# A change to a kernel

A Trainium2 kernel in raw Bass. Each change is traced through the code before it is run; then its result is given, and at the end why.

## The inputs

From the reference program:

~~~python
D_MODEL = 1024
BATCH = 1
SEQ = 256
DEPTH = 2
PLE_DIM = 256
N_MIXERS = 2
D_FF = 2816
FFN_HALF = 0.5
MLA_HEADS = 16
MLA_Q_RANK = 512
MLA_KV_RANK = 256
MLA_NOPE = 64
MLA_ROPE = 32
MLA_V = 64
ROPE_THETA = 10000.0
FOX_HEADS = 16
FOX_HEAD_DIM = 64
Q_BLOCK = 128
EPS = 1e-6
N_MLA_LAYERS = (DEPTH + N_MIXERS - 1) // N_MIXERS
N_FOX_LAYERS = DEPTH // N_MIXERS
DEPTH_2 = 1
BRANCH_W = D_MODEL // 2
POOL_WINDOWS = (2, 4, 8, 16)
N_POOL_GROUPS = len(POOL_WINDOWS)
POOL_GROUP_W = BRANCH_W // N_POOL_GROUPS
DILATED_GROUPS = ((128, 1), (512, 4), (2048, 16))
N_ATT_GROUPS = len(DILATED_GROUPS)
HEAD_DIM = 64
HEADS_PER_GROUP = BRANCH_W // HEAD_DIM
N_ATT_HEADS = N_ATT_GROUPS * HEADS_PER_GROUP
QKV_W = N_ATT_HEADS * HEAD_DIM
NUM_BUCKETS = 32
MAX_DISTANCE = 1024
IN_W = 2 * BRANCH_W + 3 * QKV_W + BRANCH_W + 2 * D_MODEL
RMS_EPS = 1e-6
NEG_INF = -1e30
_drawn_inputs = setup_inputs
def setup_inputs(seed=0):
    out = dict(first_inputs(seed))
    for name, value in second_inputs(seed + 1).items():
        if name != "x":
            out[name + "_2"] = value
    return out
def setup_inputs(seed=0):
    import zlib
    import numpy as np
    out = dict(_drawn_inputs(seed))
    spreads = {}
    factors = {'mla_g_q_lat': 3.292,
     'mla_g_qn': 3.404,
     'mla_g_kn': 3.43,
     'fox_g_qn': 3.068,
     'fox_g_kn': 2.706,
     'norm_gain_2': 3.971,
     'b_gate_2': 28.701,
     'rel_bias_2': 4.641,
     'pool_scale_2': 3.137}
    for name, (base, spread) in spreads.items():
        noise = np.random.default_rng([zlib.crc32(name.encode()), seed]).standard_normal(out[name].shape)
        drawn = base * np.exp(spread * noise) if base else spread * noise
        out[name] = __import__('jax').numpy.asarray(drawn.astype(out[name].dtype))
    for name, factor in factors.items():
        out[name] = (out[name] * factor).astype(out[name].dtype)
    return out
~~~

## The kernel

This version passes the check below. Parts that the changes do not touch are left out, as marked.

~~~python
from contextlib import ExitStack
import numpy as np
import concourse.bass as bass
from concourse import mybir
F32 = mybir.dt.float32
F32R = mybir.dt.float32r
BF16 = mybir.dt.bfloat16
I32 = mybir.dt.int32
ALU = mybir.AluOpType
ACT = mybir.ActivationFunctionType
AX = mybir.AxisListType.X
P = 128
S = 256
NT = S // P
D = 1024
DK = D // P
# ... lines 17 to 19 left out
H = 16
# ... lines 21 to 49 left out
def plan():
    sizes = {
# ... lines 52 to 56 left out
        "fox": (17, 9, (H, H, H, H + 3), (H, H, H, H + 3)),
# ... lines 58 to 61 left out
    order = [("n0", "norm"), ("f0", "ffn_t"), ("n1", "norm"), ("mla", "mla"), ("n2", "norm"),
             ("f1", "ffn_p"), ("n3", "norm"), ("p0", "ple"), ("n4", "norm"), ("f2", "ffn"), ("n5", "norm"),
             ("fox", "fox"), ("n6", "norm"), ("f3", "ffn_p"), ("n7", "norm"), ("p1", "ple"), ("n8", "norm"),
# ... lines 65 to 76 left out
def heads_at():
    before = {"mla": (1, 1, 1, 0), "fox": (0, 0, 0, 3), "b2": (0, 0, 0, 2)}
# ... lines 79 to 85 left out
PAIRS = H // 2
# ... lines 87 to 97 left out
def build(nc, I, out):
    with ExitStack() as ctx:
# ... lines 100 to 196 left out
        oh = x("oh", [P, DK, S], F32R)
# ... lines 198 to 201 left out
        ol = x("ol", [P, DK, S], F32R)
# ... lines 203 to 253 left out
        oh_done = sem("oh_done")
# ... lines 255 to 298 left out
        ol_done = sem("ol_done")
# ... lines 300 to 326 left out
        def columns(g):
            gm, gx = PLAN["mla"][0], PLAN["fox"][0]
# ... lines 329 to 347 left out
        def _(sp):
            def room(g, i=0):
                if g >= RING + 2:
                    sp.wait_ge(lo_done, g - RING - 1 + RING * i)
                elif g >= RING:
# ... lines 353 to 412 left out
            g = PLAN["fox"][0]
# ... lines 414 to 437 left out
        def rows_ready(eng, r, t):
            if r == 0:
                eng.wait_ge(x_in[t], 16)
            elif r in (4, 8):
                eng.wait_ge(h_added, NT * (r // 4 - 1) + t + 1)
            else:
                q = {1: PLAN["f0"][1] + 12, 2: PLAN["mla"][1] + 11 + H, 3: PLAN["f1"][1] + 12,
                     5: PLAN["f2"][1] + 12, 6: PLAN["fox"][1] + 8, 7: PLAN["f3"][1] + 12,
# ... lines 446 to 462 left out
        def of(j):
            return hn[:, j // 4, (j % 4) * S:(j % 4 + 1) * S]
        OH = {"mla": 0, "fox": 4, "b2": 4 + PAIRS}
        @block.tensor
        def _(pe):
# ... lines 468 to 482 left out
            def products(dst, hi, lo, rhs_h, rhs_l, first, last):
                pe.matmul(dst, hi, rhs_h, start=first, stop=False)
                pe.matmul(dst, hi, rhs_l, start=False, stop=False)
                return pe.matmul(dst, lo, rhs_h, start=False, stop=last)
            def tall_group(g, q, ah_, al_, k0, kts, n, first, last, x_wait=None):
                s = g % RING
                for k in range(kts):
# ... lines 490 to 492 left out
                    for t in range(NT):
                        mm = products(acc(q, t)[:, 0:n], ah_[:, k0 + k, t * P:(t + 1) * P],
                                      al_[:, k0 + k, t * P:(t + 1) * P],
                                      wh[:, s, k * n:(k + 1) * n], wl[:, s, k * n:(k + 1) * n],
                                      first and k == 0, last and k == kts - 1)
# ... lines 498 to 500 left out
            def wide_tile(g, q, t, ah_, al_, k0, first, last, between=None, x_wait=None):
                s = g % RING
                for k in range(2):
# ... lines 504 to 509 left out
                    st, en = first and k == 0, last and k == 1
# ... lines 511 to 578 left out
            def first_fill(name, r, g, q, n=512):
                ready = x_wait(name)
                for t in range(NT):
                    open_tile(q, t)
                    for k in range(DK):
# ... lines 584 to 588 left out
                        elif t == 0 and k % 4 == 0:
# ... lines 590 to 734 left out
            def o_high(k, first):
                wait_group(PLAN["mla"][0] + 10 + k // 2)
                pe.wait_ge(oh_done, OH["mla"] + k % 2 + 1)
                for n in range(2):
                    s, w = o_slot(k, n)
                    fill = PLAN["mla"][1] + 10 + H + n
                    if first:
                        open_tile(fill, 0)
                    pe.matmul(acc(fill, 0), xh[:, k, 0:P], wh[:, s, w], start=first, stop=False)
# ... lines 744 to 834 left out
            def ple(name, nname, r, after, r_after):
# ... lines 836 to 847 left out
                for t in range(NT):
                    for n in range(2):
                        open_tile(q + 2 + n, t)
                        for k in range(2):
# ... lines 852 to 854 left out
                            elif t + n + k == 3:
# ... lines 856 to 862 left out
            g, q, f, r = PLAN["fox"]
            hr = HEADS["fox"][1]
            def even(i):
                if i < PAIRS:
                    fill = q + fox_fill(1 if i < PAIRS // 2 else 4)
                    if i % (PAIRS // 2) == 0:
# ... lines 869 to 875 left out
                if 0 <= j < PAIRS:
                    fill = q + fox_fill(2 if j < PAIRS // 2 else 5)
                    if j % (PAIRS // 2) == 0:
# ... lines 879 to 895 left out
            def odd(i):
                if i < PAIRS:
# ... lines 898 to 910 left out
                if 0 <= j < PAIRS:
# ... lines 912 to 969 left out
            def o_rows(j, t):
                s = (g + 13 + j // 2) % RING
                if t == 0:
                    wait_group(g + 13 + j // 2)
                    pe.wait_ge(ol_done, j + 1)
                for n in range(2):
# ... lines 976 to 978 left out
                    mm = products(acc(q + 7 + n, t), oh[:, j, t * P:(t + 1) * P], ol[:, j, t * P:(t + 1) * P],
# ... lines 980 to 984 left out
            for n in range(FOX_REST, 2 * PAIRS + 3):
# ... lines 986 to 1164 left out
        def _(act):
            act.dma_start(ident[:, :], I["c_mats"][0]).then_inc(ident_in, 16)
            act.dma_start(gains[:, :], I["gains"]).then_inc(gains_in, 16)
            done = [2]
# ... lines 1169 to 1180 left out
            def split_half(n):
                g = done[0]
# ... lines 1183 to 1186 left out
                if n:
                    e.then_inc(hi_done, 1)
                    done[0] += 1
            def split_to(n):
                for g in range(done[0], min(n, NGROUPS)):
                    split(g)
                done[0] = max(done[0], min(n, NGROUPS))
            def split_halves():
                g = done[0]
# ... lines 1196 to 1201 left out
                done[0] += 1
# ... lines 1203 to 1216 left out
            def norm(name, r, before=None, gate=False):
                for t in range(NT):
# ... lines 1219 to 1226 left out
                    if r == 1 and t:
                        split_halves()
                        squares(r, 0)
                        split_to(done[0] + 1)
                        squares(r, 1)
                        continue
                    if r != 1 and t == (0 if r else NT - 1):
                        split_to(done[0] + 1)
# ... lines 1235 to 1239 left out
            def ffn(name, r):
# ... lines 1241 to 1270 left out
                done[0] = g0 + 2 * FCH + 2
# ... lines 1272 to 1392 left out
            def round_rows(fills):
                for b in range(4):
                    act.wait_ge(m_ready[b], fills[b] + 1)
                    t = b // 2
                    act.activation(xh[:, b % 2::2, t * P:(t + 1) * P], M[:, b, :].rearrange("p (k n) -> p k n", k=4),
                                   ACT.Copy).then_inc(oh_done, 1)
# ... lines 1399 to 1431 left out
            g, q, f, r = PLAN["fox"]
            split_to(g + 4)
            hf, hr = HEADS["fox"]
            def even(i):
                if i < PAIRS:
                    act.wait_ge(m_ready[0], hf[0] + 2 * i + 1)
                    act.activation(qTf[:, :], M[:, 0, 0:S], ACT.Copy, scale=headg[:, 2:3]).then_inc(m_read[0], 1)
                if 0 <= i - 2 < PAIRS:
                    j = i - 2
                    act.wait_ge(m_ready[3], hf[3] + 2 * j + 2)
                    act.activation(of(j), M[:, 3, 0:S], ACT.Copy).then_inc(m_read[3], 1)
            def odd(i):
                if 0 <= i - 2 < PAIRS:
                    j = i - 2
                    act.wait_ge(m_read[2], hr[2] + 2 * j + 2)
                    act.activation(oh[:, j, :], of(j), ACT.Copy).then_inc(oh_done, 1)
                j = i - 1
                if 0 <= j < PAIRS:
                    act.wait_ge(m_ready[3], hf[3] + 2 * j + 1)
                    act.activation(pTf[:, 1, :], M[:, 3, 0:3 * P], ACT.Copy).then_inc(m_read[3], 1)
                if i < PAIRS:
# ... lines 1453 to 1493 left out
            for n in range(FOX_REST, 2 * PAIRS + 4):
# ... lines 1495 to 1532 left out
            for c, (what, j) in enumerate(B2_CHUNKS):
                fill = q + B2_FILL[c]
                for k in range(2):
# ... lines 1536 to 1543 left out
                    if k == 1:
                        for t in range(NT):
# ... lines 1546 to 1549 left out
                            elif what in ("a_gate", "b_gp"):
# ... lines 1551 to 1553 left out
                            elif what == "g":
# ... lines 1555 to 1566 left out
                if c == 12:
                    pf = q + B2_YAT
                    for k in range(4):
                        act.wait_ge(acc_ready, pf + 1)
                        act.activation(yah[:, k, :], acc(pf, k // 2)[:, (k % 2) * S:(k % 2 + 1) * S], ACT.Copy,
                                       scale=gains[:, G_POOL + k:G_POOL + k + 1]).then_inc(oh_done, 1)
                if c == 14:
                    pf = q + B2_YBT
                    for b in range(2):
                        act.wait_ge(acc_ready, pf + 1)
                        act.activation(ybh[:, 2 * b:2 * b + 2, :], acc(pf, b).rearrange("p (k n) -> p k n", k=2),
                                       ACT.Copy).then_inc(oh_done, 1)
            split_to(g + 39)
            for b in range(4):
# ... lines 1581 to 1584 left out
                act.activation(zh[:, b % 2::2, t * P:(t + 1) * P], M[:, b, :].rearrange("p (k n) -> p k n", k=4),
                               ACT.Copy).then_inc(oh_done, 1)
# ... lines 1587 to 1597 left out
        def _(dve):
            done = [2]
# ... lines 1600 to 1604 left out
            def piece(k):
                w = slice(512 * (k % 4), 512 * (k % 4) + 512)
                dve.wait_ge(piece_hi, k + 1)
                dve.tensor_tensor(wl[:, k // 4, w], raw[:, k // 4, w], wh[:, k // 4, w].bitcast(F32), ALU.subtract)\
                   .then_inc(piece_lo, 1)
            def split(g, i=0):
                s, n = g % RING, columns(g)
                dve.wait_ge(hi_done, g - 1 + RING * i)
                dve.tensor_tensor(wl[:, s, 0:n], raw[:, s, 0:n], wh[:, s, 0:n].bitcast(F32), ALU.subtract)\
                   .then_inc(lo_done, 1)
            def split_quarter(n):
                g = done[0]
                s, w = g % RING, slice(n * GC // 4, (n + 1) * GC // 4)
                dve.wait_ge(hi_done, g - 1)
                e = dve.tensor_tensor(wl[:, s, w], raw[:, s, w], wh[:, s, w].bitcast(F32), ALU.subtract)
                if n == 3:
                    e.then_inc(lo_done, 1)
                    done[0] += 1
            def split_half(n):
                g = done[0]
                s, w = g % RING, slice(n * GC // 2, (n + 1) * GC // 2)
                dve.wait_ge(hi_done, g - 1)
                e = dve.tensor_tensor(wl[:, s, w], raw[:, s, w], wh[:, s, w].bitcast(F32), ALU.subtract)
                if n:
                    e.then_inc(lo_done, 1)
                    done[0] += 1
            def split_to(n):
                for g in range(done[0], min(n, NGROUPS)):
                    split(g)
                done[0] = max(done[0], min(n, NGROUPS))
            def split_halves():
                g = done[0]
                s = g % RING
                for n in range(2):
# ... lines 1639 to 1641 left out
                    dve.tensor_tensor(wl[:, s, w], raw[:, s, w], wh[:, s, w].bitcast(F32), ALU.subtract)\
                       .then_inc((lo_half, lo_done)[n], 1)
                done[0] += 1
            def rest_x(name, r, t, k, n):
                dve.wait_ge(xh_done, NT * DK * r + n + 1)
                c = NORM_GAIN[r] + k
                dve.scalar_tensor_tensor(x_cols(xl, r, k, t), turned(r, k, t), gains[:, c:c + 1],
                                         x_cols(xh, r, k, t).bitcast(F32),
                                         ALU.mult, ALU.subtract).then_inc(m_read[place(r, k, t)[0]], 1)
# ... lines 1651 to 1711 left out
            def next_norm(name, r, q, g, scale, more=1):
# ... lines 1713 to 1723 left out
                for t in range(NT):
                    residual(q, g, scale, t)
                    if t and more == 2:
                        split_to(done[0] + more)
                    rest(name, r, t)
                if more == 1:
                    split_to(done[0] + more)
            def ffn(name, r, after):
# ... lines 1732 to 1740 left out
                def rest_a(c, i=0):
                    b = c % 2
                    dve.wait_ge(ah_done, base + c + 1 + 2 * i)
                    dve.tensor_tensor(al[:, bass.ds(i * 4 + 2 * c, 2), :], pair(M[:, b, :]),
                                      ah[:, bass.ds(i * 4 + 2 * c, 2), :].bitcast(F32), ALU.subtract)\
# ... lines 1746 to 1761 left out
                done[0] = g0 + 2 * FCH + 2
                split_to(g0 + 2 * FCH + 3)
                rest_a(FCH - 1)
                if name in ("f1", "f3"):
                    dve.wait_ge(ph_done, 1 if name == "f1" else 2)
                    dve.tensor_tensor(pl[:, :, :], pair(M[:, 2, :]), ph[:, :, :].bitcast(F32), ALU.subtract)\
# ... lines 1768 to 1789 left out
            def rest_latents(ks):
                for k in ks:
# ... lines 1792 to 1794 left out
                    e = dve.scalar_tensor_tensor(ll[:, k, :], M[:, k // 2, (k % 2) * S:(k % 2 + 1) * S],
                                                 gains[:, c:c + 1], lh[:, k, :].bitcast(F32),
                                                 ALU.mult, ALU.subtract)
                    if k % 2:
                        e.then_inc(m_read[k // 2], 1)
            def rotate(eng, x1, x2, table, tmp, ln):
                for n, (x, c) in enumerate(((x1, 0), (x2, 1), (x1, 2), (x2, 3))):
                    ln(eng.tensor_tensor(tmp[n], x, table[c], ALU.mult))
                ln(eng.tensor_tensor(x1, tmp[0], tmp[1], ALU.subtract))
# ... lines 1804 to 1818 left out
            def sum_queries(c, t):
                dve.wait_ge(heads_sq, 2 * NT * c + NT + t + 1)
                dve.tensor_reduce(hss[:, t, 8 * c:8 * c + 8], heads3(sqb[:, t, 768 * c:768 * c + 768], DQ),
                                  AX, ALU.add).then_inc(heads_ss, 1)
            def scale_keys(c, t):
                dve.wait_ge(heads_rstd, 2 * NT * c + t + 1)
                kv = heads3(kn[:, t, :], DQ)[:, 8 * c:8 * c + 8]
                by = hrs[:, 2 + t, 8 * c:8 * c + 8].unsqueeze(2)
                dve.tensor_tensor(kv[:, :, 0:NOPE], kv[:, :, 0:NOPE], by.to_broadcast([P, 8, NOPE]), ALU.mult)
                dve.tensor_tensor(kv[:, :, NOPE:DQ], kpe[:, t, :].unsqueeze(1).to_broadcast([P, 8, ROPE]),
                                  by.to_broadcast([P, 8, ROPE]), ALU.mult).then_inc(heads_ready, 1)
# ... lines 1830 to 1842 left out
                                  ALU.mult).then_inc(acc_read[fill % 2], 1)
            keys_values(0, 0)
            rest_latents(range(4))
            keys_values(0, 1)
            split_to(g + 8)
            for t in range(NT):
                sum_keys(0, t)
            queries(0)
            split_to(g + 9)
            dve.wait_ge(acc_read[q % 2], acc_reads(q))
            for t in range(NT):
                rotate(dve, kpe[:, t, 0:16], kpe[:, t, 16:32], [tab[:, 1, t, c, :] for c in range(4)],
                       [kpr[:, 0, 0:16], kpr[:, 0, 16:32], kpr[:, 1, 0:16], kpr[:, 1, 16:32]], link)
            queries(1)
            for t in range(NT):
                sum_queries(0, t)
            keys_values(1, 0)
            split_to(g + 10)
            keys_values(1, 1)
            for t in range(NT):
                scale_keys(0, t)
            queries(2)
            split_to(g + 11)
            queries(3)
            def heads():
                f, r = HEADS["mla"]
                sq = PLAN["mla"][1] + S_FILL
                def copy_keys(i):
                    tb, tn = i % 2, i // 2
                    dve.wait_ge(m_ready[tb], f[tb] + tn + 1)
                    if i >= 2:
                        dve.wait_ge(acc_ready, sq + i - 1)
                    dve.wait_ge(m_read[tb], r[tb] + 2 * tn + 1)
                    dve.tensor_scalar(qkT[0:DQ, i % 2, S:2 * S], M[0:DQ, tb, S:2 * S],
                                      headg[0:DQ, 1:2], None, ALU.mult).then_inc(m_read[tb], 1)
                def maxima(j):
                    dve.wait_ge(acc_ready, sq + j + 1)
                    sc = acc(sq + j, 0)
                    mx = mxp[:, j % 2, :]
                    dve.tensor_reduce(mx[:, 0:1], sc[:, 0:P], AX, ALU.max, negate=True)
                    link(dve.tensor_reduce(mx[:, 1:2], sc[:, P:3 * P], AX, ALU.max, negate=True))
                    if j % 8 == 0:
                        dve.wait_ge(heads_rstd, 2 * NT * (j // 8) + 2 * NT)
                    dve.tensor_tensor(nmx[:, :, j], mx, hrs[:, 0:NT, j], ALU.mult).then_inc(max_done, 1)
                def copy_turned(j):
                    dve.wait_ge(m_ready[2], f[2] + j + 1)
                    if j >= 2:
                        dve.wait_ge(m_ready[3], f[3] + j - 1)
                    dve.tensor_copy(pT[:, j % 2, :], M[:, 2, 0:3 * P]).then_inc(m_read[2], 1)
                    dve.wait_ge(acc_read[(sq + j) % 2], acc_reads(sq + j))
                    dve.reciprocal(rin[:, :, j:j + 1], rs[:, :, j:j + 1]).then_inc(rin_done, 1)
                def outputs(j):
                    dve.wait_ge(m_ready[3], f[3] + j + 1)
                    dve.wait_ge(rin_done, j + 1)
                    dve.tensor_tensor(hn[:, :, j * HD:(j + 1) * HD],
                                      M[:, 3, 0:2 * HD].rearrange("p (t d) -> p t d", t=NT),
                                      rin[:, :, j:j + 1].to_broadcast([P, NT, HD]), ALU.mult)\
                       .then_inc(m_read[3], 1)
                def step(i):
                    if 0 <= i - 1 < H:
                        maxima(i - 1)
                    if i < H:
                        copy_keys(i)
                    if 0 <= i - 2 < H:
                        copy_turned(i - 2)
                    if 0 <= i - 3 < H:
                        outputs(i - 3)
                def begin():
                    copy_keys(0)
                    copy_keys(1)
                    sum_keys(1, 0)
                    maxima(0)
                    copy_keys(2)
                    maxima(1)
                    sum_keys(1, 1)
                    copy_keys(3)
                    maxima(2)
                    copy_turned(0)
                    copy_keys(4)
                    maxima(3)
# ... lines 1923 to 1936 stand in the diff
                    t = b // 2
                    dve.wait_ge(oh_done, done + b + 1)
                    dve.tensor_tensor(xl[:, b % 2::2, t * P:(t + 1) * P],
                                      M[:, b, :].rearrange("p (k n) -> p k n", k=4),
                                      xh[:, b % 2::2, t * P:(t + 1) * P].bitcast(F32), ALU.subtract)\
                       .then_inc(m_read[b], 1)
            def matrix_out(g, q, r, nname):
                residual(q, g + 3, 1.0, 0)
                split_to(g + 6)
                rest(nname, r, 0)
                residual(q, g + 3, 1.0, 1)
                split_to(done[0] + 1)
                rest(nname, r, 1)
            first = done[0]
            begin, step = heads()
            begin()
            for i in range(6, H + 3):
                if i == H + 2:
                    rest_rows(OH["mla"], range(1))
# ... lines 1956 to 1963 stand in the diff
            def ple(name, nname, r, after):
                g, q, _, _ = PLAN[name]
                def embed(t, n, between=None):
                    fill = q + 2 + n
                    if t == 0:
                        dve.wait_ge(acc_ready, fill + 1)
                    elif n == 0:
                        dve.wait_ge(proj_ready, 1 if name == "p0" else 2)
                    else:
                        dve.wait_ge(w_used, g + 5)
                    dve.wait_ge(acc_read[(q + n) % 2], acc_reads(q + n))
                    cols = slice(512 * n, 512 * n + 512)
                    dve.tensor_tensor(gate[:, t, cols], acc(fill, t), gate[:, t, cols], ALU.mult)\
                       .then_inc(acc_read[fill % 2], 1)
                    if between:
                        between()
                    dve.wait_ge(acc_read[fill % 2], acc_reads(fill) - 1 + t)
                    e = dve.tensor_tensor(h[:, t, cols], h[:, t, cols], gate[:, t, cols], ALU.add)
                    if n:
                        e.then_inc(h_added, 1)
                    elif name == "p1":
                        e.then_inc(h_half, 1)
                split_to(g + 7)
                embed(0, 0)
                embed(0, 1)
                embed(1, 0)
                if after == "n8":
                    rest_x(after, r + 1, 0, 0, 0)
                    embed(1, 1, lambda: rest_x(after, r + 1, 1, 0, 1))
                    for n, (t, k) in enumerate(BY_FEATURES):
                        if k:
                            rest_x(after, r + 1, t, k, n)
                else:
                    rest(after, r + 1, 0)
                    embed(1, 1)
                    rest(after, r + 1, 1)
                split_to(done[0] + 1)
            ple("p0", "n3", 3, "n4")
            ffn("f2", 4, "n5")
            g, q, f, r = PLAN["fox"]
            split_to(g + 4)
            hf, hr = HEADS["fox"]
            def sum_heads(m):
                for t in range(NT):
                    dve.wait_ge(heads_sq, 8 + 2 * m + t + 1)
                    dve.tensor_reduce(hss[:, t, 8 * (m % 2):8 * (m % 2) + 8], heads3(sqf[:, m % 2, t, :], HD),
                                      AX, ALU.add).then_inc(heads_ss, 1)
            def scale_heads(m):
                n = m + m // 2
                fill = q + fox_fill(n)
                if n == 0:
                    dve.wait_ge(acc_read[fill % 2], acc_reads(fill))
                for t in range(NT):
                    dve.wait_ge(heads_rstd, 8 + 2 * m + t + 1)
                    o = heads3((qf, kf)[m % 2][:, t, 512 * (m // 2):512 * (m // 2) + 512], HD)
                    e = dve.tensor_tensor(o, o if n == 0 else heads3(acc(fill, t), HD),
                                          hrs[:, t, 8 * (m % 2):8 * (m % 2) + 8].unsqueeze(2).to_broadcast([P, 8, HD]),
                                          ALU.mult)
                    if n:
                        e.then_inc(acc_read[fill % 2], 1)
            def part_at(n):
                if n - 1 in FOX_SPLITS:
                    split_half(0)
                    if n == FOX_SPLITS[-1] + 1:
                        split_half(1)
                elif n - 2 in FOX_SPLITS[:-1]:
                    split_half(1)
            def even(i):
                if i < PAIRS:
                    dve.wait_ge(m_ready[1], hf[1] + 2 * i + 1)
                    dve.tensor_scalar(kTf[:, :], M[:, 1, 0:S], headg[:, 3:4], None, ALU.mult).then_inc(m_read[1], 1)
                part_at(2 * i)
                j = i - 2
                if 0 <= j < PAIRS:
                    dve.wait_ge(m_ready[2], hf[2] + 2 * j + 2)
# ... lines 2039 to 2048 stand in the diff
                    link(dve.reciprocal(rin[:, :, 2 * j:2 * j + 2], rs[:, :, 2 * j:2 * j + 2]))
                    dve.tensor_copy(rinw[:, j % 2, :, :, :],
                                    rin[:, :, 2 * j:2 * j + 2].unsqueeze(3).to_broadcast([P, NT, 2, HD]))\
                       .then_inc(rin_done, 1)
                if i < PAIRS:
                    if i >= 2:
                        dve.wait_ge(m_ready[3], hf[3] + 2 * i - 4 + 1)
                    if i == 0:
                        dve.wait_ge(decay_in, 16 * NT)
                    for lane in range(2):
                        head = 2 * i + lane
                        dve.wait_ge(m_ready[lane], hf[lane] + 2 * i + 2)
                        pv = prf[:, i % 2, lane, :]
                        dve.tensor_tensor_reduce(pv[:, 0:P], M[:, lane, 0:P], decay[:, 1, head, :], 1.0, 3.0e38,
                                                 ALU.add, ALU.min, nmx[:, 0, head:head + 1])
                        dve.tensor_tensor_reduce(pv[:, P:3 * P].rearrange("p (t k) -> p t k", t=NT),
                                                 M[:, lane, P:3 * P].rearrange("p (t k) -> p t k", t=NT),
                                                 decay[:, :, head, :], 1.0, 3.0e38,
                                                 ALU.add, ALU.min, nmx[:, 1, head:head + 1])\
                           .then_inc(m_read[lane], 1)
                j = i - 1
# ... lines 2070 to 2075 stand in the diff
                    n = FOX_AT[at]
                    (odd if n % 2 else even)(n // 2)
            split_to(g + 5)
            sum_heads(0)
            dve.wait_ge(w_used, g + 3)
            dve.tensor_copy(flT[:, :], acc(q + 1, 0)[0:H, 0:S]).then_inc(acc_read[(q + 1) % 2], NT)
            scale_heads(0)
            dve.wait_ge(m_ready[3], f[3] + 1)
            for t in range(NT):
                e = dve.scalar_tensor_tensor(fl[:, 0, t, :], M[:, 3, t * H:(t + 1) * H], scaled(5, t), bf[:, :],
                                             ALU.mult, ALU.add)
            e.then_inc(m_read[3], 1)
            for n in range(1, 6):
                m = n - n // 3
                for k in range(2):
                    w = fox_group(n) + k
                    attend((w, 0))
                    split_to(g + w + 3)
                    if w == 3:
                        dve.wait_ge(forget_exp, 3)
                        for t in range(NT):
                            dve.scalar_tensor_tensor(fl[:, 2, t, :], fl[:, 0, t, :], 0.0, fl[:, 1, t, :],
                                                     ALU.min, ALU.subtract).then_inc(forget_in, 1)
                    if w == 4:
                        dve.wait_ge(m_ready[3], f[3] + 2)
                        dve.tensor_copy(fl[:, 0, :, :], M[:, 3, 0:2 * H].rearrange("p (t h) -> p t h", t=NT))\
                           .then_inc(m_read[3], 1)
                    if w == 5:
                        dve.wait_ge(m_ready[3], f[3] + 3)
                        dve.tensor_copy(crows[:, :], M[0:NT * H, 3, 0:P]).then_inc(m_read[3], 1)
                    attend((w, 1))
                if n % 3 < 2:
                    sum_heads(m)
                    split_to(g + w + 4)
                    scale_heads(m)
            for n in range(FOX_REST, 2 * PAIRS + 4):
                (odd if n % 2 else even)(n // 2)
            matrix_out(g + 13, q + 7, 6, "n6")
            ffn("f3", 6, "n7")
            ple("p1", "n7", 7, "n8")
            g, q, _, _ = PLAN["b2"]
            hf, hr = HEADS["b2"]
            def even(i):
                if i < NU:
                    n = 256 if UNITS[i][0] == 0 else 512
                    dve.wait_ge(m_ready[1], hf[1] + 2 * i + 1)
                    dve.tensor_copy(kT2[:, 0:n], M[:, 1, 0:n]).then_inc(m_read[1], 1)
                if i:
                    dve.wait_ge(m_ready[2], hf[2] + 2 * i - 1)
                    dve.tensor_copy(pT2[:, 0, :], M[:, 2, :]).then_inc(m_read[2], 1)
            def odd(i):
                if i < NU:
                    grp, n = UNITS[i]
                    for lane in range(2):
                        dve.wait_ge(m_ready[lane], hf[lane] + 2 * i + 2)
                        if lane == 0:
                            dve.wait_ge(win_in[i % 2], WIN_IN[i])
                        sc, pv = M[:, lane, :], pr2[:, lane, :]
                        if grp == 0:
                            wv = win[:, i % 2, 512 * lane:512 * lane + 512]
                            by = "p (t k) -> p t k"
                            nv = nmx[:, :, 2 * n + lane]
                            e = dve.tensor_tensor(pv, sc, wv, ALU.add)
                            pv = pv.rearrange(by, t=NT)
                        else:
                            wv = win[:, i % 2, 256 * lane:256 * lane + 256].rearrange("p (m k) -> p m k", m=2)
                            by = "p (m t k) -> p m t k"
                            pv, sc = (v.rearrange(by, m=2, t=NT) for v in (pv, sc))
                            j = H8 * grp + 4 * n + lane
                            nv = nmx[:, :, j:j + 3:2].rearrange("p t m -> p m t")
                            e = dve.tensor_tensor(pv, sc, wv.unsqueeze(2).to_broadcast([P, 2, NT, P]), ALU.add)
                        e.then_inc(m_read[lane], 1)
                        dve.wait_ge(m_read[lane], hr[lane] + 2 * i + 2)
                        dve.tensor_reduce(nv, pv, AX, ALU.max, negate=True).then_inc(max_done, 1)
                if i:
                    grp, n = UNITS[i - 1]
                    w = P if grp == 0 else 2 * P
                    dve.wait_ge(m_ready[2], hf[2] + 2 * i)
                    o = 512 * grp + w * n
                    dve.tensor_copy(oraw[:, :, o:o + w], M[:, 2, 0:2 * w].rearrange("p (t d) -> p t d", t=NT))\
# ... lines 2156 to 2162 left out
            def combine():
# ... lines 2164 to 2172 left out
                for j in range(G3):
                    e = dve.tensor_tensor(c_in[:, :, j, :], low, nm[:, :, j, :], ALU.subtract)
# ... lines 2175 to 2183 left out
            for c, (what, j) in enumerate(B2_CHUNKS):
                fill = q + B2_FILL[c]
                for k in range(2):
# ... lines 2187 to 2201 left out
                    if k == 1:
                        for t in range(NT):
# ... lines 2204 to 2207 left out
                            elif what == "g":
# ... lines 2209 to 2220 left out
                if c == 12:
                    pf = q + B2_YAT
                    for k in range(4):
                        if k % 2 == 0:
                            dve.wait_ge(oh_done, OH["b2"] + k + 2)
                        e = dve.scalar_tensor_tensor(yal[:, k, :],
                                                     acc(pf, k // 2)[:, (k % 2) * S:(k % 2 + 1) * S],
                                                     gains[:, G_POOL + k:G_POOL + k + 1],
                                                     yah[:, k, :].bitcast(F32), ALU.mult, ALU.subtract)
                        if k % 2:
                            e.then_inc(acc_read[pf % 2], 1)
                if c == 14:
                    pf = q + B2_YBT
                    for b in range(2):
                        dve.wait_ge(oh_done, OH["b2"] + 4 + b + 1)
                        dve.tensor_tensor(ybl[:, 2 * b:2 * b + 2, :], pair(acc(pf, b)),
                                          ybh[:, 2 * b:2 * b + 2, :].bitcast(F32), ALU.subtract)\
# ... lines 2238 to 2247 left out
            for t in range(NT):
# ... lines 2249 to 2259 left out
                for b in (2 * t, 2 * t + 1):
                    dve.wait_ge(oh_done, OH["b2"] + 6 + b + 1)
                    dve.tensor_tensor(zl[:, b % 2::2, t * P:(t + 1) * P],
                                      M[:, b, :].rearrange("p (k n) -> p k n", k=4),
                                      zh[:, b % 2::2, t * P:(t + 1) * P].bitcast(F32), ALU.subtract)\
# ... lines 2265 to 2284 left out
        def _(pool):
# ... lines 2286 to 2316 left out
            for c in range(2):
# ... lines 2318 to 2320 left out
                for t in range(NT):
# ... lines 2322 to 2332 left out
                    pool.tensor_tensor(x1, m4[0], m4[1], ALU.subtract)
# ... lines 2334 to 2349 left out
            for c in range(4):
# ... lines 2351 to 2357 left out
                if c == 1:
                    pool.wait_ge(m_read[3], HEADS["fox"][1][3])
# ... lines 2360 to 2490 left out
~~~

## The check

Each version is built for the chip and then run in the instruction-level simulator with its race detector on. The run must end, and the outputs must be finite and agree with the reference within bounds. A version can fail by a data race, a semaphore race, a deadlock, NaN or inf, wrong values, a read of memory that it has not written, or a refusal by the build. The simulator fills memory that was never written with NaN and refuses most reads of bytes that still belong to an earlier tile. The race detector takes semaphore waits and drains, with what follows from them, as order. Queue order serves between TensorE's matmuls and transposes, except in the row-tile case below; on another engine it does not order a compute instruction's write after an earlier compute instruction's read, whatever the distance. It also counts as data races, when nothing orders them, two engines on one PSUM bank and 32-partition quadrant, reads included; two matmuls from different row tiles of one tiling mode into one bank and quadrant; and two Pool instructions in which different Q7 cores both read or both write the same 16 partitions, the cores being counted from each operand's start partition. A wait on an engine's compute instruction covers its earlier compute instructions. Most reads of SBUF or PSUM bytes last written under another tensor's name are refused, padding included.

## Change 1, to the kernel above

~~~diff
--- before.py
+++ after.py
@@ -1923,14 +1923,13 @@
                     copy_turned(1)
                     outputs(0)
                     copy_keys(5)
-                    sum_queries(1, 0)
                     copy_turned(2)
                     outputs(1)
                     maxima(4)
+                    sum_queries(1, 0)
                     copy_turned(3)
                     outputs(2)
-                    for t in range(NT):
-                        scale_keys(1, t)
+                    scale_keys(1, 0)
                 return begin, step
             def rest_rows(done, banks):
                 for b in banks:
@@ -1956,8 +1955,10 @@
                 step(i)
                 if i == 6:
                     sum_queries(1, 1)
-                elif 7 <= i < 7 + 4 * (g + 14 - first):
-                    split_quarter((i - 7) % 4)
+                elif i == 7:
+                    scale_keys(1, 1)
+                elif 8 <= i < 8 + 4 * (g + 14 - first):
+                    split_quarter((i - 8) % 4)
             rest_rows(OH["mla"], range(1, 4))
             matrix_out(g + 10, q + 10 + H, 2, "n2")
             ffn("f1", 2, "n3")
@@ -2039,10 +2040,6 @@
                     dve.wait_ge(m_read[3], hr[3] + 2 * j + 2)
                     dve.tensor_tensor(of(j), M[:, 2, 0:S], of(j), ALU.mult).then_inc(m_read[2], 1)
             def odd(i):
-                if 0 <= i - 2 < PAIRS:
-                    j = i - 2
-                    dve.wait_ge(oh_done, OH["fox"] + j + 1)
-                    dve.tensor_tensor(ol[:, j, :], of(j), oh[:, j, :].bitcast(F32), ALU.subtract).then_inc(ol_done, 1)
                 if 0 <= i - 1 < PAIRS:
                     j = i - 1
                     dve.wait_ge(fox_exp, 2 * j + 2)
@@ -2070,6 +2067,10 @@
                 if 0 <= j < PAIRS:
                     dve.wait_ge(m_ready[2], hf[2] + 2 * j + 1)
                     dve.tensor_copy(pTf[:, 0, :], M[:, 2, 0:3 * P]).then_inc(m_read[2], 1)
+                if 0 <= i - 2 < PAIRS:
+                    j = i - 2
+                    dve.wait_ge(oh_done, OH["fox"] + j + 1)
+                    dve.tensor_tensor(ol[:, j, :], of(j), oh[:, j, :].bitcast(F32), ALU.subtract).then_inc(ol_done, 1)
                 part_at(2 * i + 1)
             def attend(at):
                 if at in FOX_AT:
~~~

### Trace

1. The diff, hunk by hunk.
 - `begin`: `sum_queries(1, 0)` moves after `maxima(4)`; the tail keeps only `scale_keys(1, 0)`. Touches `hss`, `kn`, `heads_ss`, `heads_ready`.
 - MLA loop: `scale_keys(1, 1)` runs at `i == 7`; the quarter splits start at 8 instead of 7. Touches `wl`, `lo_done`, `done[0]`.
 - Fox `odd(i)`, first part: the `ol[:, j, :]` subtract with its `oh_done` wait is removed.
 - Fox `odd(i)`, second part: the same block is added after the `pTf[:, 0, :]` copy, before `part_at`.

2. `sum_queries(1, 0)`. It waits `heads_sq` for 2·2·1+2+0+1 = 7 and increments `heads_ss`. The DVE order of increments is still `sum_keys(1,0)`, `sum_keys(1,1)`, `sum_queries(1,0)`, then `sum_queries(1,1)` after `step(6)`, so counts keep their meaning. Could ACT wait for this sum before the exp that `copy_turned(2)` needs? ACT's MLA order is left out, so this remains unsettled and carries no verdict.

3. `scale_keys(1, 1)`. It waits `heads_rstd` for 4+1+1 = 6 and increments `heads_ready`, after `scale_keys(1, 0)` (wait 5), so the count order is unchanged. It serves heads 8 to 15. Who needs it first? `copy_keys(8)` is in `step(8)`, after it. `step(7)` runs `maxima(6)`, `copy_keys(7)`, `copy_turned(5)`, `outputs(4)`, all for heads of the first half. Whether PE issues head 8's transposes ahead of those is in left-out lines. On the printed order nothing in `step(7)` consumes the late half.

4. The quarters. After `split_to(g + 11)`, `done[0]` is g+11, and the calls up to `first = done[0]` (`queries(3)`, the definitions, `begin()`) show no further split, so `first` = g+11. Then `4 * (g + 14 - first)` = 12. The loop is `for i in range(6, H + 3)` with H = 16: i = 6 to 18.
 Before: 7 ≤ i < 19, i = 7 to 18, twelve trips, quarter (i-7)%4 ending with 3 at i = 18. This exactly fills the loop.
 After: 8 ≤ i < 20, but the loop stops at 18. Trips: i = 8–11 do group g+11 (`lo_done` at 11), i = 12–15 do g+12 (at 15), i = 16, 17, 18 do quarters 0, 1, 2 of g+13. i = 19 never occurs.

5. What the lost trip carries: `if n == 3: e.then_inc(lo_done, 1); done[0] += 1`. So group g+13 has its last quarter of `wl` unwritten, `lo_done` is one short, and `done[0]` stays g+13. Does a later split repair this? `rest_rows(OH["mla"], range(1, 4))` writes only `xl`. Then `matrix_out(g + 10, ...)` begins with `residual(q, g + 3, 1.0, 0)`, that is, group g+13; only after it comes `split_to(g + 6)` = `split_to(g + 16)`, which would start at g+13 and finish the group.

6. Does `residual` depend on that group? The output projection uses groups `PLAN["mla"][0] + 10 + k // 2` for eight k, ending at g+13, as `o_high`'s `wait_group` shows. `residual` adds the finished fill of tile 0, which needs g+13's low part. PE gets that part only after `lo_done` counts g+13. `wait_group`'s and `residual`'s bodies are left out, but `lo_done` is the increment DVE attaches on finishing a group, and `residual` is handed group g+13 itself. So DVE waits for PE's completed sum, PE waits for DVE's `lo_done`, and the split that would satisfy it sits behind the wait in DVE's queue. The Trainium skill's PSUM page states that VectorE queues are strict FIFO, so the later split cannot overtake. The cycle closes.

7. Fox subtract. For i = 2, j = 0: waits `oh_done` ≥ 5, which ACT raises in its `odd(2)` as its first action; it needs `m_read[2]` from DVE's earlier `even`, hence already issued. Last trip: n = 19, `odd(9)`, j = 7, still reached by `range(FOX_REST, 2 * PAIRS + 4)`. `of(j)`, `oh[:, j]` and `ol[:, j]` have a separate slice per j, and PE reads `ol` after `ol_done` ≥ j+1. The exp-dependent instructions before it do not name `ol`. Closed on the printed lines.

8. Weighing: the fox move and the key scaling show no fault. The lost quarter is arithmetic, independent of schedule, and met at the end of the MLA block. Wrong `wl` bytes would matter only if PE did not wait on `lo_done`. The forecast is a stop with PE and DVE waiting on each other.

Verdict before the run: it deadlocks (chance of passing: 4 in 100).

### Result

The version deadlocked.

~~~text
DeadlockException: Deadlock detected!
simulate(): machine quiescent with 30 timeline(s) still parked — deadlock:
  core 0 I-10327: parked on SemWait { wait: SyncWait { sync_type: semaphore, id: 139, ant_name: Some("sq_done"), wait_mode: sem_ge_imm, wait_value: Some(5), wait_reg: None }, receive_overhead_ns: 35 }
  core 0 I-10572: parked on SemWait { wait: SyncWait { sync_type: semaphore, id: 124, ant_name: Some("lo_done"), wait_mode: sem_ge_reg, wait_value: None, wait_reg: Some("SP_tmp_351") }, receive_overhead_ns: 0 }
  core 0 I-2261: parked on SemWait { wait: SyncWait { sync_type: semaphore, id: 124, ant_name: Some("lo_done"), wait_mode: sem_ge_imm, wait_value: Some(45), wait_reg: None }, receive_overhead_ns: 12 }
[cut]
~~~

## Trying a fix

Steps 4 to 6 found this. The message's `lo_done` wait for 45 is likely PE's wait for group `g + 13`, whose fourth `split_quarter` falls at `i == 19`; the `sq_done` 5 wait is likely the next norm behind it. The twelve trips need `i == 7` back.

~~~diff
--- before.py
+++ after.py
@@ -1958,6 +1958,6 @@
                 elif i == 7:
                     scale_keys(1, 1)
-                elif 8 <= i < 8 + 4 * (g + 14 - first):
-                    split_quarter((i - 8) % 4)
+                if 7 <= i < 7 + 4 * (g + 14 - first):
+                    split_quarter((i - 7) % 4)
             rest_rows(OH["mla"], range(1, 4))
             matrix_out(g + 10, q + 10 + H, 2, "n2")
~~~

At `i == 7` DVE now scales the keys and then splits a quarter, so quarters run for `i` from 7 to 18 and `g + 13` is counted before `residual`. Each quarter keeps the place after `step(i)` that it had in the passing kernel, and `scale_keys(1, 1)` waits only for `heads_rstd` 6. The remaining risk is the moved fox subtract, which the stop hid: PE's left-out order might need `ol_done` before it fills bank 2. Chance of passing: 86 in 100.

The patched version passed the check.

The run confirms that the twelfth quarter ends the deadlock and that the fox move passes beside it; the patched version was not run on a chip. The patch cures the fault. It gives up only the quarter-free trip at `i == 7`. "The twelve trips need `i == 7` back" is too strong: a start at 8 with `split_quarter(3)` also called at `i == H + 2`, before `matrix_out`, supplies the same increment.

## Why change 1 failed

In `split_quarter` only `n == 3` raises `lo_done` and `done[0]`, so a group counts only with its fourth quarter. Before the change the window of twelve trips filled the loop's last twelve exactly, with none to spare.

A chip would hang as well: the Trainium skill's page on hangs names unsatisfiable semaphore waits as a cause, and its PSUM page makes the VectorE queue strict FIFO. No chip run was made.

The trace in hindsight. The forecast was right, by the real cause. Step 4 decided it, with steps 5 and 6 following the missing increment. Step 4 has one slip: it lists `begin()` among the calls up to `first = done[0]`, while in the code `begin()` stands after that line. The printed `begin()` splits nothing, so the count is unchanged. Step 2 left open ACT's MLA order, and step 3 the tensor engine's; the patched version passes with the moved `sum_queries(1, 0)` and with `scale_keys(1, 1)` at `i == 7`. It keeps the fox move of step 7 too. Step 6 rested on the left-out bodies of `wait_group` and `residual`; the parked `lo_done` waits and the pass once the quarter is back bear it out.

To carry over. When work spread over the trips of a fixed loop is moved to start later, count the trips that remain against the pieces, and see which increment hangs on the last piece and what waits for it before any later catch-up.
